# A change to a kernel

A Trainium2 kernel in Tile. Each change is traced through the code before it is run; then its result is given, and at the end why.

## The inputs

From the reference program:

~~~python
D_MODEL = 2048
BATCH = 1
SEQ = 256
DEPTH = 1
MEM_LEN = 256
BRANCH_W = D_MODEL // 2
N_BRANCH = 4
MOBA_HEADS = 8
MOBA_HEAD_DIM = BRANCH_W // MOBA_HEADS
MOBA_BLOCK = 256
MOBA_TOPK = 3
MOBA_Q_CHUNK = 16
CONV_WIDTH = 3
DSA_HEADS = 8
DSA_HEAD_DIM = BRANCH_W // DSA_HEADS
IDX_HEADS = 4
IDX_DIM = 64
DSA_TOPK_MAX = 256
DSA_Q_CHUNK = 64
MEM_HEADS = 4
MEM_HEAD_DIM = BRANCH_W // MEM_HEADS
EPS = 1e-6
SPLIT_SIZES = (BRANCH_W,) * 14 + (IDX_HEADS * IDX_DIM, IDX_DIM, IDX_HEADS) + (D_MODEL,) * N_BRANCH
IN_COLS = 14 * BRANCH_W + IDX_HEADS * IDX_DIM + IDX_DIM + IDX_HEADS + N_BRANCH * D_MODEL
kernel_name = 'hybrid_moba_conv_dsa_memory_gated'
_drawn_inputs = setup_inputs
def setup_inputs(seed: int = 0) -> dict:
    key = jax.random.key(seed)
    ks = jax.random.split(key, 11)
    f32 = jnp.float32
    x = jax.random.normal(ks[0], (BATCH, SEQ, D_MODEL), f32)
    mem = jax.random.normal(ks[1], (BATCH, MEM_LEN, D_MODEL), f32)
    ln_g = 1.0 + 0.02 * jax.random.normal(ks[2], (DEPTH, D_MODEL), f32)
    w_in = jax.random.normal(ks[3], (DEPTH, D_MODEL, IN_COLS), f32) * D_MODEL ** -0.5
    conv_w = jax.random.normal(ks[4], (DEPTH, CONV_WIDTH, BRANCH_W), f32) * CONV_WIDTH ** -0.5
    conv_b = 0.02 * jax.random.normal(ks[5], (DEPTH, BRANCH_W), f32)
    mem_ln_g = 1.0 + 0.02 * jax.random.normal(ks[6], (DEPTH, D_MODEL), f32)
    w_mem_kv = jax.random.normal(ks[7], (DEPTH, D_MODEL, 2 * BRANCH_W), f32) * D_MODEL ** -0.5
    w_branch = jax.random.normal(ks[8], (DEPTH, N_BRANCH, BRANCH_W, D_MODEL), f32) * BRANCH_W ** -0.5
    w_out = jax.random.normal(ks[9], (DEPTH, D_MODEL, D_MODEL), f32) * D_MODEL ** -0.5
    final_g = 1.0 + 0.02 * jax.random.normal(ks[10], (D_MODEL,), f32)
    return {'x': x, 'mem': mem, 'ln_g': ln_g, 'w_in': w_in, 'conv_w': conv_w, 'conv_b': conv_b,
            'mem_ln_g': mem_ln_g, 'w_mem_kv': w_mem_kv, 'w_branch': w_branch, 'w_out': w_out,
            'final_g': final_g}
def setup_inputs(seed=0):
    import zlib
    import numpy as np
    out = dict(_drawn_inputs(seed))
    spreads = {}
    factors = {'ln_g': 3.618, 'conv_b': 34.32, 'mem_ln_g': 24.45, 'final_g': 8.206}
    for name, (base, spread) in spreads.items():
        noise = np.random.default_rng([zlib.crc32(name.encode()), seed]).standard_normal(out[name].shape)
        drawn = base * np.exp(spread * noise) if base else spread * noise
        out[name] = __import__('jax').numpy.asarray(drawn.astype(out[name].dtype))
    for name, factor in factors.items():
        out[name] = (out[name] * factor).astype(out[name].dtype)
    return out
~~~

## The kernel

This version passes the check below. Lines that stand in the diff are not repeated here, as marked.

~~~python
import itertools
from contextlib import ExitStack
import concourse.bass as bass
import concourse.tile as tile
from concourse import mybir
from concourse.masks import make_identity
from concourse._compat import with_exitstack
F32 = mybir.dt.float32
F32R = mybir.dt.float32r
AF = mybir.ActivationFunctionType
ALU = mybir.AluOpType
AX = mybir.AxisListType
P = 128
T = 256
D = 2048
W = 1024
KC = D // P
NB = 512
EPS = 1e-6
NEG = -1e30
TAKEN = -3e38
TB = 256
A_Q, A_K, A_V, A_G = 0, W, 2 * W, 3 * W
C_B, C_C, C_H, C_G = 4 * W, 5 * W, 6 * W, 7 * W
S_Q, S_K, S_V, S_G = 8 * W, 9 * W, 10 * W, 11 * W
M_Q, M_G = 12 * W, 13 * W
# ... lines 27 to 54 stand in the diff
    g_m = const.tile([P, KC], F32, name="g_m")
    cw = const.tile([P, 3, 8], F32, name="cw")
    cb = const.tile([P, 8], F32, name="cb")
    nc.gpsimd.dma_start(out=g_x, in_=ln_g)
    nc.gpsimd.dma_start(out=g_m, in_=mem_ln_g)
    nc.gpsimd.dma_start(out=cw, in_=conv_w)
    nc.gpsimd.dma_start(out=cb, in_=conv_b)
    ident = const.tile([P, P], F32, name="ident")
    make_identity(nc, ident)
    warm = tmp.tile([P, 256], F32, name="sm", tag="sm")
    nc.vector.memset(warm, 0.0)
    table = const.tile([P, 2], F32, name="table")
    nc.vector.memset(table, 0.0)
    nc.scalar.activation(out=table[:, 0:1], in_=table[:, 0:1], func=AF.Copy, scale=table[:, 1:2])
    wp = bank("warm", "pp")
    for _ in range(5):
        nc.tensor.matmul(wp[:, 0:256], lhsT=warm[:, 128:256], rhs=warm, start=True, stop=True)
    mhalf = const.tile([P, 2], F32, name="mhalf")
    nc.gpsimd.memset(mhalf, -0.5)
    mask_a = const.tile([P, 384], F32, name="mask_a")
    nc.gpsimd.memset(mask_a, 0.0)
    nc.gpsimd.affine_select(out=mask_a[:, 0:128], in_=mask_a[:, 0:128], compare_op=ALU.is_ge,
                            fill=NEG, base=0, pattern=[[-1, 128]], channel_multiplier=1)
    nc.gpsimd.affine_select(out=mask_a[:, 128:384], in_=mask_a[:, 128:384], compare_op=ALU.is_ge,
                            fill=NEG, base=128, pattern=[[-1, 256]], channel_multiplier=1)
    def split(hi, lo, src):
        nc.scalar.copy(out=hi, in_=src)
# ... lines 82 to 88 stand in the diff
        c = src.shape[2]
        per, half = 4 * NB // w, 2 * NB // w
        for k0 in range(0, src.shape[1], per):
            raw = raw_tile(w)[:, :, :c]
            nc.sync.dma_start(out=raw, in_=src[:, k0:k0 + per])
            for h0 in range(0, per, half):
                hi, lo = parts_tiles(w, c)
                split(hi, lo, raw[:, h0:h0 + half])
                for k in range(half):
                    yield hi[:, k], lo[:, k], k0 + h0 + k
    def split_tokens(raw, k, g, dst):
        gs = g[:, k:k + 1]
        nc.scalar.activation(out=dst[:, 0], in_=raw, func=AF.Copy, scale=gs)
# ... lines 102 to 142 stand in the diff
        nc.scalar.activation(out=raw, in_=raw, func=AF.Square, accum_out=ss[:, t:t + 1])
    def inv_rms(ss, name):
        col = const.tile([P, 2], F32, name=name + "_col")
        nc.vector.tensor_scalar(ss, ss, 1.0 / D, EPS, op0=ALU.mult, op1=ALU.add)
        nc.gpsimd.tensor_tensor(out=col, in0=ss, in1=mhalf, op=ALU.pow)
        row = const.tile([P, T], F32, name=name + "_row")
        pr = bank("pr", "s")[:, :T]
        for t in range(2):
            nc.tensor.transpose(pr[:, t * P:(t + 1) * P], col[:, t:t + 1].to_broadcast([P, P]), ident)
        nc.vector.tensor_copy(out=row, in_=pr)
        return col, row
    def rows(r, n):
        return r.unsqueeze(1).to_broadcast([P, n, T])
# ... lines 156 to 194 stand in the diff
        return t
    def matmul3(o, a, b, start=True, stop=True, **kw):
        nc.tensor.matmul(o, lhsT=a[:, 0], rhs=b[:, 0], start=start, stop=False, **kw)
        nc.tensor.matmul(o, lhsT=a[:, 0], rhs=b[:, 1], start=False, stop=False, **kw)
# ... lines 199 to 206 stand in the diff
            s = bank("s", "s")[:, :384]
            nc.tensor.matmul(s[:, 0:128], lhsT=q[:, h, 0:128], rhs=k[:, h, 0:128], start=True, stop=True)
            matmul3(s[:, 128:384], in_parts(q[:, h, 128:256]), in_parts(k[:, h]))
            sm = tmp.tile([P, 384], F32, name="sm", tag="sm")
            nc.vector.scalar_tensor_tensor(out=sm, in0=s, scalar=scale, in1=mask, op0=ALU.mult, op1=ALU.add)
            st = tmp.tile([P, 3, 2], F32, name="st")
            pr = tmp.tile([P, 512], F32, name="pr")[:, :384]
            for t, cs in ((0, slice(0, 128)), (1, slice(128, 384))):
                nc.vector.tensor_reduce(out=st[:, 0, t:t + 1], in_=sm[:, cs], axis=AX.X, op=ALU.max, negate=True)
                nc.scalar.activation(out=pr[:, cs], in_=sm[:, cs], func=AF.Exp, bias=st[:, 0, t:t + 1],
                                     accum_out=st[:, 1, t:t + 1])
            nc.vector.reciprocal(st[:, 2], st[:, 1])
            for t, cs in ((0, slice(0, 128)), (1, slice(128, 384))):
                nc.vector.tensor_scalar(pr[:, cs], pr[:, cs], st[:, 2, t:t + 1], None, op0=ALU.mult)
            pp = bank("pp", "pp")[:, :384]
            for i in range(3):
                nc.tensor.transpose(pp[:, i * P:(i + 1) * P], pr[:, i * P:(i + 1) * P], ident)
            pt = pt_tile()
            split(pt[:, 0, 0:256], pt[:, 1, 0:256], pp[:, 0:256])
            last = pr[:, 256:384]
            nc.scalar.copy(out=last, in_=pp[:, 256:384])
            if h % 2 == 0:
                yp = halves(bank("yp", "yp"))
            hs = slice(h * P, (h + 1) * P)
            matmul3(yp[:, h % 2, :], in_parts(v[:, 0, hs]), pt[:, :, 0:256], stop=False, skip_group_check=True)
# ... lines 232 to 241 stand in the diff
            qk = [(in_parts(q[:, 2 * h + c]), in_parts(k[:, 2 * h + c])) for c in range(2)]
            for t in range(2):
                for c, (qc, kc) in enumerate(qk):
                    matmul3(s[:, t], qc[:, :, t * P:(t + 1) * P], kc, start=(c == 0), stop=(c == 1))
            st = tmp.tile([P, 3, 2], F32, name="st")
            nc.vector.tensor_reduce(out=st[:, 2], in_=s, axis=AX.X, op=ALU.max, negate=True)
            nc.vector.tensor_scalar(st[:, 0], st[:, 2], scale, None, op0=ALU.mult)
            pr = tmp.tile([P, 512], F32, name="pr").rearrange("p (t m) -> p t m", t=2)
            for t in range(2):
                nc.scalar.activation(out=pr[:, t], in_=s[:, t], func=AF.Exp, bias=st[:, 0, t:t + 1],
                                     scale=scale, accum_out=st[:, 1, t:t + 1])
            nc.vector.reciprocal(st[:, 2], st[:, 1])
            for t in range(2):
                nc.vector.tensor_scalar(pr[:, t], pr[:, t], st[:, 2, t:t + 1], None, op0=ALU.mult)
            pp = halves(bank("pp", "pp"))
            for t in range(2):
                for m in range(2):
                    nc.tensor.transpose(pp[:, m, t * P:(t + 1) * P], pr[:, t, m * P:(m + 1) * P], ident)
            pt = pt_tile().rearrange("p s (m t) -> p s m t", m=2)
            split(pt[:, 0], pt[:, 1], pp)
            yp = halves(bank("yp", "yp"))
            vm = [in_parts(v[:, m, h * 256:(h + 1) * 256]) for m in range(2)]
# ... lines 264 to 280 stand in the diff
        wp = bank("wp", "pp")
        for t in range(2):
            nc.tensor.transpose(wp[:, t * 68:(t + 1) * 68], ikw[:, t * P:(t + 1) * P], ident[0:68, 0:68])
        wi = const.tile([P, 2, 4], F32, name="wi")
        for t in range(2):
            nc.vector.tensor_scalar(wi[:, t], wp[:, t * 68 + 64:t * 68 + 68], 64 ** -0.5 * 4 ** -0.5, None,
                                    op0=ALU.mult)
        return iq, ikp, wi
    def indexer(iq, ikp, wi):
        mask = const.tile([P, 384], F32, name="mask_s")
        score = const.tile([P, 384], F32, name="score")
        m8 = const.tile([P, 8], F32, name="m8")
        for j in range(4):
            lg = bank("lg", "s")[:, :384]
            nc.tensor.matmul(lg[:, 0:128], lhsT=iq[:, j // 2, 0:128], rhs=ikp[:, j % 2, 0:128], start=True, stop=True)
            nc.tensor.matmul(lg[:, 128:384], lhsT=iq[:, j // 2, 128:256], rhs=ikp[:, j % 2], start=True, stop=True)
            rl = tmp.tile([P, 384], F32, name="sm", tag="sm")
            nc.scalar.activation(out=rl, in_=lg, func=AF.Relu)
            for t, cs in ((0, slice(0, 128)), (1, slice(128, 384))):
                w = wi[:, t, j:j + 1]
                if j == 0:
                    nc.vector.tensor_scalar(score[:, cs], rl[:, cs], w, 0.0, op0=ALU.mult, op1=ALU.add)
                else:
                    nc.vector.scalar_tensor_tensor(out=score[:, cs], in0=rl[:, cs], scalar=w, in1=score[:, cs],
                                                   op0=ALU.mult, op1=ALU.add)
        nc.vector.tensor_add(score, score, mask_a)
        for cs in (slice(0, 128), slice(128, 384)):
            for _ in range(TOPK // 8):
                nc.vector.max(out=m8, in_=score[:, cs])
                nc.vector.match_replace(out=score[:, cs], in_to_replace=m8, in_values=score[:, cs], imm_value=TAKEN)
        nc.vector.tensor_scalar(mask, score, -2e38, NEG, op0=ALU.is_gt, op1=ALU.mult)
# ... lines 312 to 344 stand in the diff
            n = 1 if k0 == 0 else 2
            for k in range(k0, k0 + 4, n):
                nc.sync.dma_start(out=xraw[:, k:k + n], in_=xT[:, k:k + n])
                for i in range(n):
                    nc.sync.dma_start(out=raw[:, k + i - k0], in_=src[:, k + i])
                for i in range(n):
# ... lines 351 to 366 stand in the diff
            raw = raw_tile(T)
            nc.sync.dma_start(out=raw, in_=memT[:, 8 * b:8 * b + 8])
            for k in range(8):
                split_tokens(raw[:, k], 8 * b + k, g_m, m_hl[b][:, k])
        else:
            square_sums(mem, b - 2, m_ss)
# ... lines 373 to 438 stand in the diff
            pp = halves(bank("pp", "s"))
            for i in range(2):
# ... lines 441 to 450 stand in the diff
    blocks = [(0, NB), (NB, NB), (2 * NB, NB), (3 * NB, 256), (3 * NB + 256, 256)]
    last = len(blocks) - 1
    ss = const.tile([P, 2, last + 1], F32, name="o_ss")
    pre = const.tile([P, 2], F32, name="o_pre")
    var = const.tile([P, 2], F32, name="o_var")
# ... lines 456 to 465 stand in the diff
            if n == last - 1:
                nc.vector.tensor_reduce(out=pre[:, t:t + 1], in_=ss[:, t, :last], axis=AX.X, op=ALU.add)
                nc.vector.tensor_scalar(pre[:, t:t + 1], pre[:, t:t + 1], 1.0 / D, EPS, op0=ALU.mult, op1=ALU.add)
            if n == last:
                nc.vector.tensor_scalar(var[:, t:t + 1], ss[:, t, n:], 1.0 / D, pre[:, t:t + 1], op0=ALU.mult,
                                        op1=ALU.add)
                nc.gpsimd.tensor_tensor(out=inv[:, t:t + 1], in0=var[:, t:t + 1], in1=mhalf[:, 0:1], op=ALU.pow)
                nc.vector.tensor_mul(o, o, fg[:, ns])
                for eng, cs in ((nc.vector, slice(0, 512)), (nc.scalar, slice(512, 1280)), (nc.vector, slice(1280, D))):
                    o = xr[t][:, cs]
                    if eng is nc.vector:
                        nc.vector.tensor_scalar(o, o, inv[:, t:t + 1], None, op0=ALU.mult)
                    else:
                        nc.scalar.activation(out=o, in_=o, func=AF.Copy, scale=inv[:, t:t + 1])
                    (nc.scalar if eng is nc.scalar else nc.sync).dma_start(out=out[t * P:(t + 1) * P, cs], in_=o)
def kernel(x, mem, ln_g, w_in, conv_w, conv_b, mem_ln_g, w_mem_kv, w_branch, w_out, final_g):
    import numpy as np
    import concourse.bacc as bacc
    from concourse.bass_utils import run_bass_kernel_spmd
    def columns(v):
        return v.reshape(-1, P).T
    def chunks(v):
        return v.reshape(-1, P, v.shape[1]).transpose(1, 0, 2)
    def blocks(v, c):
        return v.reshape(-1, P, v.shape[1] // c, c).transpose(2, 1, 0, 3)
    w, kv = w_in[0], w_mem_kv[0]
# ... lines 492 to 499 stand in the diff
        "w_branch": np.stack([blocks(v, NB) for v in w_branch[0]]), "w_out": blocks(w_out[0], NB),
        "final_g": final_g,
    }
    arrays = {f"in_{n}": np.ascontiguousarray(a) for n, a in arrays.items()}
    nc = bacc.Bacc("TRN2", target_bir_lowering=False, num_devices=1)
    args = [nc.dram_tensor(n, a.shape, mybir.dt.from_np(a.dtype), kind="ExternalInput").ap()
            for n, a in arrays.items()]
    args.append(nc.dram_tensor("out_0", (T, D), F32, kind="ExternalOutput").ap())
    with tile.TileContext(nc, schedule_with_timeline_sim=True) as tc:
        hybrid_kernel(tc, *args)
    r = run_bass_kernel_spmd(nc, [arrays], core_ids=[0])
    return r.results[0]["out_0"].reshape(x.shape)
~~~

## The check

Each version is built for the chip and then run in the instruction-level simulator with its race detector on. The run must end, and the outputs must be finite and agree with the reference within bounds. A version can fail by a data race, a semaphore race, a deadlock, NaN or inf, wrong values, a read of memory that it has not written, or a refusal by the build. The simulator fills memory that was never written with NaN and refuses most reads of bytes that still belong to an earlier tile. Tile gives a tile its slot at its first write; tiles of one tag take their slots in the order in which the code first writes them, while other ready work may be reordered; a deadlock over slots is found when the kernel is built. The race detector takes semaphore waits and drains, with what follows from them, as order. Queue order serves between TensorE's matmuls and transposes, except in the row-tile case below; on another engine it does not order a compute instruction's write after an earlier compute instruction's read, whatever the distance. It also counts as data races, when nothing orders them, two engines on one PSUM bank and 32-partition quadrant, reads included; two matmuls from different row tiles of one tiling mode into one bank and quadrant; and two Pool instructions in which different Q7 cores both read or both write the same 16 partitions, the cores being counted from each operand's start partition. A wait on an engine's compute instruction covers its earlier compute instructions. Most reads of SBUF or PSUM bytes last written under another tensor's name are refused, padding included.

## Change 1, to the kernel above

~~~diff
--- before.py
+++ after.py
@@ -27,28 +27,28 @@
 I_ALL = 14 * W
 N_IDX = 324
 R_0 = 14 * W + N_IDX
-SECTIONS = [(c, W) for c in (A_Q, A_K, A_G, C_B, C_C, C_H, C_G, S_Q, S_K, S_G, M_Q, M_G)]
+BR_A, BR_C, BR_S, BR_M = 0, 1, 2, 3
+SECTIONS = [(c, W) for c in (A_Q, A_K, A_V, A_G, C_B, C_C, C_H, C_G, S_Q, S_K, S_V, S_G, M_G)] + [(R_0, 4 * D)]
 FIRST = {}
 for _c, _n in SECTIONS:
-    FIRST[_c] = sum(n for c, n in SECTIONS if c < _c) // TB
-BR_A, BR_C, BR_S, BR_M = 0, 1, 2, 3
-V_S, V_A, GATES = 0, 2, 4
+    FIRST[_c] = sum(n for c, n in SECTIONS[:[c for c, _ in SECTIONS].index(_c)]) // NB
 TOPK = 64
 @with_exitstack
-def hybrid_kernel(ctx, tc, x, xT, mem, memT, ln_g, mem_ln_g, w_t, w_n, w_idx, conv_w, conv_b, w_mem_k, w_mem_v,
+def hybrid_kernel(ctx, tc, x, xT, mem, memT, ln_g, mem_ln_g, w_mq, w_n, w_idx, conv_w, conv_b, w_mem_k, w_mem_v,
                   w_branch, w_out, final_g, out):
     nc = tc.nc
     PS = bass.MemoryType.PSUM
     const = ctx.enter_context(tc.tile_pool(name="const", bufs=1))
     big = ctx.enter_context(tc.tile_pool(name="big", bufs=1))
-    rawp = ctx.enter_context(tc.tile_pool(name="rawp", bufs=3))
+    rawp = ctx.enter_context(tc.tile_pool(name="rawp", bufs=4))
     spl = ctx.enter_context(tc.tile_pool(name="spl", bufs=4))
     prt = ctx.enter_context(tc.tile_pool(name="prt", bufs=4))
     ptp = ctx.enter_context(tc.tile_pool(name="ptp", bufs=1))
     tmp = ctx.enter_context(tc.tile_pool(name="tmp", bufs=2))
     banks = ctx.enter_context(tc.tile_pool(name="banks", bufs=1, space=PS))
-    def bank(name, tag="acc"):
-        return banks.tile([P, NB], F32, name=name, tag=tag, bufs={"acc": 4, "s": 2}.get(tag, 1))
+    def bank(name, tag):
+        return banks.tile([P, NB], F32, name=name, tag=tag, bufs=1 if tag in ("pp", "yp") else 2)
+    turn = itertools.cycle("ab")
     def halves(b):
         return b.rearrange("p (n t) -> p n t", n=2)
     g_x = const.tile([P, KC], F32, name="g_x")
@@ -82,7 +82,7 @@
         nc.vector.tensor_sub(out=lo, in0=src, in1=hi.bitcast(F32))
     def raw_tile(c):
         return rawp.tile([P, 4 * NB], F32, name="raw", tag="raw").rearrange("p (k c) -> p k c", c=c)
-    def parts_tiles(w, c):
+    def parts_tiles(w=NB, c=NB):
         return [spl.tile([P, 2 * NB], F32R, name=n, tag=n).rearrange("p (k c) -> p k c", c=w)[:, :, :c]
                 for n in ("hi", "lo")]
     def split_weights(src, w):
@@ -102,41 +102,118 @@
         nc.vector.scalar_tensor_tensor(out=dst[:, 1], in0=raw, scalar=gs, in1=dst[:, 0].bitcast(F32),
                                        op0=ALU.mult, op1=ALU.subtract)
     def products_t(o, hi, lo, k, nk, act):
-        nc.tensor.matmul(o, lhsT=hi, rhs=act(k), start=(k == 0), stop=False)
-        nc.tensor.matmul(o[:, 1], lhsT=lo, rhs=act(k)[:, 0], start=False, stop=(k == nk - 1))
+        a = act(k)
+        nc.tensor.matmul(o, lhsT=hi, rhs=a[:, 0], start=(k == 0), stop=False)
+        nc.tensor.matmul(o, lhsT=hi, rhs=a[:, 1], start=False, stop=False)
+        nc.tensor.matmul(o, lhsT=lo, rhs=a[:, 0], start=False, stop=(k == nk - 1))
     def project_t(src, act):
         nk, c = src.shape[1:]
-        acc = [halves(bank("acc")) for _ in range(0, c, P)]
+        tag = next(turn)
+        acc = [bank("acc", tag)[:, :T] for _ in range(0, c, P)]
         for hi, lo, k in split_weights(src, TB):
             for j, c0 in enumerate(range(0, c, P)):
                 c1 = min(c0 + P, c)
                 products_t(acc[j][:c1 - c0], hi[:, c0:c1], lo[:, c0:c1], k, nk, act)
         return acc
-    def sum_t(dst, acc, row=None, rows=P):
+    def copy_t(dst, acc, rows=P):
         for j, a in enumerate(acc):
-            low = tmp.tile([P, T], F32, name="low")
-            nc.scalar.copy(out=low[:rows], in_=a[:rows, 1])
-            nc.vector.tensor_add(dst[:, j], a[:rows, 0], low[:rows])
-            if row is not None:
-                nc.vector.tensor_mul(dst[:, j], dst[:, j], row[:rows])
+            nc.scalar.copy(out=dst[:, j], in_=a[:rows])
     def products(o, ah, al, hi, lo, start, stop):
         nc.tensor.matmul(o, lhsT=ah, rhs=hi, start=start, stop=False)
         nc.tensor.matmul(o, lhsT=ah, rhs=lo, start=False, stop=False)
         nc.tensor.matmul(o, lhsT=al, rhs=hi, start=False, stop=stop)
-    def project(srcs, act, name, t_outer=False):
-        nk = srcs[0].shape[1]
-        acc = [[bank(name)[:, :src.shape[2]] for src in srcs] for t in range(2)]
-        parts = [split_weights(src, src.shape[2]) for src in srcs]
+    def project(src, act, name, t_outer=False):
+        nk, c = src.shape[1:]
+        tag = next(turn)
+        acc = [bank(name, tag)[:, :c] for t in range(2)]
+        parts = split_weights(src, c)
         if t_outer:
-            held = list(parts[0])
-            steps = ((p, t, 0) for t in range(2) for p in held)
+            held = list(parts)
+            steps = ((p, t) for t in range(2) for p in held)
         else:
-            steps = ((p, t, n) for k0 in range(0, nk, 4) for n in range(len(srcs))
-                     for p in itertools.islice(parts[n], 4) for t in range(2))
-        for (hi, lo, k), t, n in steps:
+            steps = ((p, t) for p in parts for t in range(2))
+        for (hi, lo, k), t in steps:
             a = act(k)[:, :, t * P:(t + 1) * P]
-            products(acc[t][n], a[:, 0], a[:, 1], hi, lo, k == 0, k == nk - 1)
+            products(acc[t], a[:, 0], a[:, 1], hi, lo, k == 0, k == nk - 1)
         return acc
+    def quarter(src, k0):
+        raw = raw_tile(NB)
+        nc.sync.dma_start(out=raw, in_=src[:, k0:k0 + 4])
+        return raw
+    def quarter_parts(raw):
+        for h in (0, 2):
+            hi, lo = parts_tiles()
+            split(hi, lo, raw[:, h:h + 2])
+            for i in range(2):
+                yield hi[:, i], lo[:, i], h + i
+    def sums_of(act, sums):
+        f = rawp.tile([P, 4 * NB], F32, name="f", tag="raw").rearrange("p (q k t) -> p q k t", q=2, t=T)
+        g = rawp.tile([P, 4 * NB], F32, name="g", tag="raw").rearrange("p (s k t) -> p s k t", s=4, t=P)
+        for i in range(2):
+            nc.vector.tensor_add(f[:, i], act(4 * i, 4)[:, :, 0].bitcast(F32), act(4 * i, 4)[:, :, 1].bitcast(F32))
+        a11, a21, a12, a22 = (f[:, i, :, t * P:(t + 1) * P] for i in range(2) for t in range(2))
+        nc.vector.tensor_add(g[:, 0], a21, a22)
+        nc.vector.tensor_sub(out=g[:, 1], in0=g[:, 0], in1=a11)
+        nc.vector.tensor_sub(out=g[:, 2], in0=a11, in1=a21)
+        nc.vector.tensor_sub(out=g[:, 3], in0=a12, in1=g[:, 1])
+        for i in range(4):
+            split(sums[:, i, :, 0], sums[:, i, :, 1], g[:, i])
+    def product(o, a, raw, start, stop):
+        for hi, lo, k in quarter_parts(raw):
+            al = a(k)
+            products(o, al[:, 0], al[:, 1], hi, lo, start and k == 0, stop and k == 3)
+    def plain(o, act, src, k0, start, stop):
+        for hi, lo, k in quarter_parts(quarter(src, k0)):
+            for t in range(2):
+                a = act(k0 + k)[:, :, t * P:(t + 1) * P]
+                products(o[t], a[:, 0], a[:, 1], hi, lo, start[t] and k == 0, stop and k == 3)
+    def part(nat, t, n):
+        return nat[:, t, n * NB:(n + 1) * NB]
+    def by_halves(srcs, act, sums, nat, done):
+        tag, other = next(turn), {"a": "b", "b": "a"}
+        other = other[tag]
+        (n00, n10), (n01, n11) = ([part(nat, t, n) for t in range(2)] for n in range(2))
+        def a(i, t):
+            return lambda k: act(4 * i + k)[:, :, t * P:(t + 1) * P]
+        def s(i):
+            return lambda k: sums[:, i, k]
+        b11, b12 = quarter(srcs[0], 0), quarter(srcs[1], 0)
+        m1 = bank("m1", tag)
+        product(m1, a(0, 0), b11, True, True)
+        nc.vector.tensor_sub(out=b11, in0=b12, in1=b11)
+        nc.scalar.copy(out=n00, in_=m1)
+        m5 = bank("m5", tag)
+        product(m5, s(0), b11, True, True)
+        b22 = quarter(srcs[1], 4)
+        nc.vector.tensor_sub(out=b11, in0=b22, in1=b11)
+        m6 = bank("m6", other)
+        product(m6, s(1), b11, True, True)
+        nc.vector.tensor_add(n01, m6, n00)
+        nc.vector.tensor_sub(out=b12, in0=b22, in1=b12)
+        m7 = bank("m7", tag)
+        product(m7, s(2), b12, True, True)
+        nc.vector.tensor_add(n10, m7, n01)
+        nc.vector.tensor_add(n01, m5, n01)
+        nc.vector.tensor_add(n11, m5, n10)
+        z = bank("z", other)
+        product(z, s(3), b22, True, False)
+        r = bank("r", other)
+        plain((z, r), act, srcs[1], 8, (False, True), False)
+        b21 = quarter(srcs[0], 4)
+        nc.vector.tensor_sub(out=b11, in0=b21, in1=b11)
+        y = bank("y", tag)
+        x = bank("x", tag)
+        product(x, a(1, 1), b11, True, False)
+        plain((z, r), act, srcs[1], 12, (False, False), True)
+        for t, (o, i) in enumerate(((n01, z), (n11, r))):
+            nc.vector.tensor_add(o, i, o)
+            done(t, 1, o, False)
+        product(y, a(1, 0), b21, True, False)
+        for k0 in (8, 12):
+            plain((y, x), act, srcs[0], k0, (False, False), k0 == 12)
+        for t, (o, i) in enumerate(((n00, y), (n10, x))):
+            nc.vector.tensor_add(o, i, o)
+            done(t, 0, o, False)
     def square_sums(src, t, ss):
         raw = rawp.tile([P, D], F32, name="raw", tag="raw")
         nc.sync.dma_start(out=raw, in_=src[t * P:(t + 1) * P])
@@ -156,39 +233,59 @@
     x_hl = big.tile([P, KC, 2, T], F32R, name="x_hl", tag="xhl")
     def x_act(k):
         return x_hl[:, k]
-    def w_sec(c0):
-        return [w_t[FIRST[c0] + b] for b in range(4)]
-    def to_heads(name, src, act, hook=None):
+    def columns(c0, nat, done, halved, srcs=None):
+        if srcs is None:
+            srcs = [w_n[FIRST[c0] + n] for n in range(2)]
+        if halved:
+            return by_halves(srcs, x_act, x_sums, nat, done)
+        for n in range(2):
+            acc = project(srcs[n], x_act, "r")
+            for t in range(2):
+                done(t, n, acc[t], True)
+    def nat_tile(name, tag="nat"):
+        return big.tile([P, 2, W], F32, name=name, tag=tag)
+    def kept(nat):
+        def done(t, n, src, psum):
+            if psum:
+                nc.scalar.copy(out=part(nat, t, n), in_=src)
+        return done
+    def through(nat, func):
+        def done(t, n, src, psum):
+            nc.scalar.activation(out=part(nat, t, n), in_=src, func=func)
+        return done
+    def times(nat, dst):
+        def done(t, n, src, psum):
+            nc.vector.tensor_mul(part(dst, t, n), src, part(dst, t, n))
+        return done
+    def transposed(nat, done):
+        for c in range(0, 8, 2):
+            pp = halves(bank("tp", "s"))
+            for i in range(2):
+                for t in range(2):
+                    nc.tensor.transpose(pp[:, i, t * P:(t + 1) * P], nat[:, t, (c + i) * P:(c + i + 1) * P], ident)
+            done(c, pp)
+    def to_heads(name, c0, halved):
         dst = big.tile([P, 8, T], F32, name=name, tag=name)
-        for b in range(4):
-            acc = project_t(src[b], act)
-            if hook is not None:
-                hook(b)
-            sum_t(dst[:, 2 * b:2 * b + 2], acc)
+        nat = nat_tile("n" + name)
+        columns(c0, nat, kept(nat), halved)
+        transposed(nat, lambda c, pp: nc.scalar.copy(out=dst[:, c:c + 2], in_=pp))
         return dst
-    def to_gate(c0):
-        dst = to_heads("gt", w_sec(c0), x_act)
-        for b in range(2):
-            s = dst[:, 4 * b:4 * b + 4]
-            nc.scalar.activation(out=s, in_=s, func=AF.Silu)
+    def to_values(c0, halved):
+        dst = nat_tile("vv", "vv")
+        columns(c0, dst, kept(dst), halved)
         return dst
-    def to_values(srcs, act, col=None):
-        dst = big.tile([P, 2, W], F32, name="vv", tag="vv")
-        for n in range(2):
-            acc = project([srcs[n]], act, "v")
-            for t in range(2):
-                d = dst[:, t, n * NB:(n + 1) * NB]
-                if col is None:
-                    nc.scalar.copy(out=d, in_=acc[t][0])
-                else:
-                    nc.vector.tensor_scalar(d, acc[t][0], col[:, t:t + 1], None, op0=ALU.mult)
-        return dst
-    def gate_y(yp, gt, y, c):
-        yt = tmp.tile([P, 2, T], F32, name="yt", tag="yt")
-        nc.vector.tensor_mul(yt, yp, gt[:, c:c + 2])
-        split(y[:, c:c + 2, 0], y[:, c:c + 2, 1], yt)
-    def y_parts():
-        return big.tile([P, 8, 2, T], F32R, name="y", tag="y")
+    def gated(gate, val):
+        y = big.tile([P, 8, 2, T], F32R, name="y", tag="y")
+        def done(c, pp):
+            yt = tmp.tile([P, 2, T], F32, name="yt", tag="yt")
+            nc.vector.tensor_mul(yt, pp, val[:, c:c + 2])
+            split(y[:, c:c + 2, 0], y[:, c:c + 2, 1], yt)
+        transposed(gate, done)
+        return y
+    def to_gate(c0, val, halved):
+        nat = nat_tile("gate")
+        columns(c0, nat, through(nat, AF.Silu), halved)
+        return gated(nat, val)
     def in_parts(src):
         t = prt.tile([P, 2, T], F32R, name="part", tag="part")[:, :, :src.shape[-1]]
         split(t[:, 0], t[:, 1], src)
@@ -199,8 +296,7 @@
         nc.tensor.matmul(o, lhsT=a[:, 1], rhs=b[:, 0], start=False, stop=stop, **kw)
     def pt_tile():
         return ptp.tile([P, 2, 512], F32R, name="pt", tag="pt")
-    def masked_attention(q, k, v, gt, mask):
-        y = y_parts()
+    def masked_attention(q, k, v, mask):
         scale = P ** -0.5
         yp = None
         for h in range(8):
@@ -232,10 +328,8 @@
             nc.tensor.matmul(yp[:, h % 2, 128:256], lhsT=v[:, 1, hs], rhs=last, start=False, stop=True,
                              skip_group_check=True)
             if h % 2 == 1:
-                gate_y(yp, gt, y, h - 1)
-        return y
-    def memory_attention(q, k, v, gt):
-        y = y_parts()
+                nc.scalar.copy(out=q[:, h - 1:h + 1], in_=yp)
+    def memory_attention(q, k, v):
         scale = 256 ** -0.5
         for h in range(4):
             s = halves(bank("s", "s"))
@@ -264,17 +358,15 @@
             for c in range(2):
                 for m in range(2):
                     matmul3(yp[:, c], vm[m][:, :, c * P:(c + 1) * P], pt[:, :, m], start=(m == 0), stop=(m == 1))
-            gate_y(yp, gt, y, 2 * h)
-        return y
+            nc.scalar.copy(out=q[:, 2 * h:2 * h + 2], in_=yp)
     def indexer_parts():
         acc = project_t(w_idx[:, :, 0:TB], x_act)
-        iq = const.tile([P, 2, T], F32, name="iq")
-        sum_t(iq, acc)
+        it = big.tile([P, 8, T], F32, name="it", tag="qt")
+        iq, ikp = it[:, 0:2], it[:, 2:4]
+        copy_t(iq, acc)
         acc = project_t(w_idx[:, :, TB:], x_act)
-        ikw = const.tile([68, 1, T], F32, name="ikw")
-        sum_t(ikw, acc, rows=68)
-        ikw = ikw[:, 0]
-        ikp = const.tile([P, 2, T], F32, name="ikp")
+        copy_t(it[0:68, 4:5], acc, rows=68)
+        ikw = it[0:68, 4]
         nc.gpsimd.memset(ikp, 0.0)
         nc.gpsimd.dma_start(out=ikp[0:64, 0], in_=ikw[0:64])
         nc.gpsimd.dma_start(out=ikp[64:128, 1], in_=ikw[0:64])
@@ -312,33 +404,31 @@
         nc.vector.tensor_tensor(out=mask, in0=mask, in1=mask_a, op=ALU.min)
         return mask
     state = {"merged": None}
-    def merge_branch(b, y, after=None):
+    def gate_columns(b, j, halved):
+        sig = nat_tile("sig")
+        columns(None, sig, through(sig, AF.Sigmoid), halved, [w_n[FIRST[R_0] + 4 * b + 2 * j + n] for n in range(2)])
+        return sig
+    def merge(b, j, sig, y, after=None):
         first = state["merged"] is None
         if first:
             state["merged"] = big.tile([P, 2, D], F32, name="merged", tag="m16a")
         merged = state["merged"]
-        for j in range(2):
-            sig = big.tile([P, 2, W], F32, name="sig", tag="m16b")
-            for i in range(2):
-                acc = project([w_n[GATES + 4 * b + 2 * j + i]], x_act, "r")
-                for t in range(2):
-                    nc.scalar.activation(out=sig[:, t, i * NB:(i + 1) * NB], in_=acc[t][0], func=AF.Sigmoid)
-            for i in range(2):
-                n = 2 * j + i
-                acc = project([w_branch[b, n]], lambda k: y[:, k], "w")
-                for t in range(2):
-                    m = merged[:, t, n * NB:(n + 1) * NB]
-                    g = sig[:, t, i * NB:(i + 1) * NB]
-                    if first:
-                        nc.vector.tensor_mul(m, acc[t][0], g)
-                    else:
-                        nc.vector.tensor_mul(g, acc[t][0], g)
-                        nc.vector.tensor_add(m, m, g)
-                if after is not None:
-                    after(n, merged)
-    def first_columns(c0, dst):
-        src = w_t[FIRST[c0]:FIRST[c0] + 2].rearrange("b p k c -> p k b c")
-        outs = [halves(bank("first", tag)) for tag in ("acc", "acc", "s", "s")]
+        for i in range(2):
+            n = 2 * j + i
+            acc = project(w_branch[b, n], lambda k: y[:, k], "w")
+            for t in range(2):
+                m = merged[:, t, n * NB:(n + 1) * NB]
+                g = part(sig, t, i)
+                if b == BR_M:
+                    nc.vector.tensor_mul(m, acc[t], g)
+                else:
+                    nc.vector.tensor_mul(g, acc[t], g)
+                    nc.vector.tensor_add(m, m, g)
+            if after is not None:
+                after(n, merged)
+    def first_columns(dst):
+        src = w_mq[0:2].rearrange("b p k c -> p k b c")
+        outs = [bank("first", tag)[:, :T] for tag in "aabb"]
         xraw = big.tile([P, KC, T], F32, name="xraw", tag="m16b")
         for k0 in range(0, KC, 4):
             raw = raw_tile(NB).rearrange("p k (b c) -> p k b c", b=2)
@@ -351,16 +441,16 @@
                     if (k + i) % 2 == 0:
                         hi, lo = parts_tiles(NB, NB)
                     split_tokens(xraw[:, k + i], k + i, g_x, x_hl[:, k + i])
-                    h, l = hi[:, (k + i) % 2], lo[:, (k + i) % 2]
-                    split(h, l, raw[:, k + i - k0].rearrange("p b c -> p (b c)"))
+                    h, lw = hi[:, (k + i) % 2], lo[:, (k + i) % 2]
+                    split(h, lw, raw[:, k + i - k0].rearrange("p b c -> p (b c)"))
                     for j in range(4):
                         js = slice(j * P, (j + 1) * P)
-                        products_t(outs[j], h[:, js], l[:, js], k + i, KC, x_act)
-        sum_t(dst[:, 0:4], outs)
+                        products_t(outs[j], h[:, js], lw[:, js], k + i, KC, x_act)
+        copy_t(dst[:, 0:4], outs)
     x_ss = const.tile([P, 2], F32, name="x_ss")
     m_ss = const.tile([P, 2], F32, name="m_ss")
     q = big.tile([P, 8, T], F32, name="qt", tag="qt")
-    first_columns(M_Q, q)
+    first_columns(q)
     m_hl = [big.tile([P, 8, 2, T], F32R, name=n, tag=n) for n in ("m16a", "m16b")]
     def load_mem(b):
         if b in (0, 1):
@@ -373,66 +463,73 @@
     def m_act(k):
         return m_hl[k // 8][:, k % 8]
     for b in range(2, 4):
-        acc = project_t(w_sec(M_Q)[b], x_act)
+        acc = project_t(w_mq[b], x_act)
         load_mem(b - 2)
-        sum_t(q[:, 2 * b:2 * b + 2], acc)
-    for t in range(2):
-        square_sums(x, t, x_ss)
-    x_col, x_row = inv_rms(x_ss, "x")
-    nc.vector.tensor_mul(q, q, rows(x_row, 8))
-    for b in (2, 3):
-        load_mem(b)
+        copy_t(q[:, 2 * b:2 * b + 2], acc)
+    norm = {}
     def normalize(b):
         ks = slice(4 * b, 4 * b + 4)
         xn = rawp.tile([P, 4 * NB], F32, name="xn", tag="raw")[:, :4 * T].rearrange("p (k t) -> p k t", t=T)
         nc.vector.tensor_add(xn, x_hl[:, ks, 0].bitcast(F32), x_hl[:, ks, 1].bitcast(F32))
-        nc.vector.tensor_mul(xn, xn, rows(x_row, 4))
+        nc.vector.tensor_mul(xn, xn, rows(norm["x_row"], 4))
         split(x_hl[:, ks, 0], x_hl[:, ks, 1], xn)
-    k = to_heads("kt", w_mem_k, m_act, normalize)
+    def x_norm():
+        norm["x_row"] = inv_rms(x_ss, "x")[1]
+        nc.vector.tensor_mul(q, q, rows(norm["x_row"], 8))
+    beside = {0: [lambda: square_sums(x, 0, x_ss)], 1: [lambda: square_sums(x, 1, x_ss), x_norm],
+              2: [lambda: normalize(0), lambda: load_mem(2)], 3: [lambda: normalize(1), lambda: load_mem(3)]}
+    k = big.tile([P, 8, T], F32, name="kt", tag="kt")
+    for b in range(4):
+        acc = project_t(w_mem_k[b], m_act)
+        for step in beside[b]:
+            step()
+        copy_t(k[:, 2 * b:2 * b + 2], acc)
     m_col, m_row = inv_rms(m_ss, "m")
     nc.vector.tensor_mul(k, k, rows(m_row, 8))
-    v = to_values([w_mem_v[0], w_mem_v[1]], m_act, m_col)
-    gt = to_gate(M_G)
-    y = memory_attention(q, k, v, gt)
-    idx = indexer_parts()
-    merge_branch(BR_M, y)
-    mask_s = indexer(*idx)
-    q = to_heads("qt", w_sec(S_Q), x_act)
-    k = to_heads("kt", w_sec(S_K), x_act)
-    v = to_values([w_n[V_S], w_n[V_S + 1]], x_act)
-    gt = to_gate(S_G)
-    y = masked_attention(q, k, v, gt, mask_s)
-    merge_branch(BR_S, y)
-    q = to_heads("qt", w_sec(A_Q), x_act)
-    k = to_heads("kt", w_sec(A_K), x_act)
-    v = to_values([w_n[V_A], w_n[V_A + 1]], x_act)
-    gt = to_gate(A_G)
-    y = masked_attention(q, k, v, gt, mask_a)
-    merge_branch(BR_A, y)
-    cc = to_heads("qt", w_sec(C_C), x_act)
+    v = nat_tile("vv", "vv")
+    for n in range(2):
+        acc = project(w_mem_v[n], m_act, "v")
+        normalize(2 + n)
+        for t in range(2):
+            nc.vector.tensor_scalar(part(v, t, n), acc[t], m_col[:, t:t + 1], None, op0=ALU.mult)
+    x_sums = big.tile([P, 4, 4, 2, P], F32R, name="x_sums", tag="m16b")
+    sums_of(lambda k0, n: x_hl[:, k0:k0 + n], x_sums)
+    memory_attention(q, k, v)
+    def finish(b, gate, val, halved, after=None):
+        y = to_gate(gate, val, False) if gate is not None else val
+        for j in range(2):
+            merge(b, j, gate_columns(b, j, halved), y, after)
+    finish(BR_M, M_G, q, True)
+    mask_s = indexer(*indexer_parts())
+    q = to_heads("qt", S_Q, True)
+    k = to_heads("kt", S_K, True)
+    v = to_values(S_V, True)
+    masked_attention(q, k, v, mask_s)
+    finish(BR_S, S_G, q, True)
+    q = to_heads("qt", A_Q, True)
+    k = to_heads("kt", A_K, True)
+    v = to_values(A_V, True)
+    masked_attention(q, k, v, mask_a)
+    finish(BR_A, A_G, q, True)
+    uu = nat_tile("uu", "vv")
+    columns(C_C, uu, kept(uu), True)
+    nat = nat_tile("ch")
+    columns(C_H, nat, times(nat, uu), True)
     u = big.tile([P, 8, T + 2], F32, name="u", tag="kt")
     nc.gpsimd.memset(u[:, :, 0:2], 0.0)
-    for b in range(4):
-        acc = project_t(w_sec(C_H)[b], x_act)
-        us, cs = u[:, 2 * b:2 * b + 2, 2:], cc[:, 2 * b:2 * b + 2]
-        sum_t(us, acc)
-        nc.vector.tensor_mul(us, us, cs)
+    transposed(uu, lambda c, pp: nc.scalar.copy(out=u[:, c:c + 2, 2:], in_=pp))
+    cc = big.tile([P, 8, T], F32, name="cc", tag="qt")
     for c in range(8):
         o = cc[:, c]
         nc.vector.tensor_scalar(o, u[:, c, 2:], cw[:, 2, c:c + 1], cb[:, c:c + 1], op0=ALU.mult, op1=ALU.add)
         for i in (1, 0):
             nc.vector.scalar_tensor_tensor(out=o, in0=u[:, c, i:i + T], scalar=cw[:, i, c:c + 1], in1=o,
                                            op0=ALU.mult, op1=ALU.add)
-    bt = to_heads("vv", w_sec(C_B), x_act)
-    for b in range(2):
-        s = slice(4 * b, 4 * b + 4)
-        nc.vector.tensor_mul(bt[:, s], bt[:, s], cc[:, s])
-    gt = to_gate(C_G)
-    y = y_parts()
-    for b in range(2):
-        s = slice(4 * b, 4 * b + 4)
-        nc.vector.tensor_mul(bt[:, s], bt[:, s], gt[:, s])
-        split(y[:, s, 0], y[:, s, 1], bt[:, s])
+    bg = nat_tile("bg", "vv")
+    columns(C_G, bg, through(bg, AF.Silu), True)
+    nat = nat_tile("cb")
+    columns(C_B, nat, times(nat, bg), True)
+    y = gated(bg, cc)
     mt = big.tile([P, KC, 2, T], F32R, name="mt", tag="xhl")
     def parts_of(n, merged):
         for c in range(4 * n, 4 * n + 4, 2):
@@ -441,10 +538,10 @@
                 for t in range(2):
                     nc.tensor.transpose(pp[:, i, t * P:(t + 1) * P], merged[:, t, (c + i) * P:(c + i + 1) * P], ident)
             split(mt[:, c:c + 2, 0], mt[:, c:c + 2, 1], pp)
-    merge_branch(BR_C, y, after=parts_of)
+    finish(BR_C, None, y, True, after=parts_of)
     xr = [big.tile([P, D], F32, name=f"xr{t}", tag=tag) for t, tag in ((0, "qt"), (1, "kt"))]
     fg = big.tile([P, D], F32, name="fg", tag="vv")
-    junk = big.tile([P, 2, NB], F32, name="junk", tag="gt")
+    junk = big.tile([P, 2, NB], F32, name="junk", tag="nat")
     for t in range(2):
         nc.gpsimd.dma_start(out=xr[t], in_=x[t * P:(t + 1) * P])
     nc.gpsimd.dma_start(out=fg, in_=final_g.partition_broadcast(P))
@@ -456,10 +553,10 @@
     inv = const.tile([P, 2], F32, name="o_inv")
     for n, (c0, c) in enumerate(blocks):
         ns = slice(c0, c0 + c)
-        acc = project([w_out[c0 // NB][:, :, c0 % NB:c0 % NB + c]], lambda k: mt[:, k], "o", t_outer=(n == last))
+        acc = project(w_out[c0 // NB][:, :, c0 % NB:c0 % NB + c], lambda k: mt[:, k], "o", t_outer=(n == last))
         for t in range(2):
             o = xr[t][:, ns]
-            nc.vector.tensor_add(o, acc[t][0], o)
+            nc.vector.tensor_add(o, acc[t], o)
             nc.scalar.activation(out=junk[:, t, :c], in_=o, func=AF.Square, accum_out=ss[:, t, n:n + 1])
             if n < last:
                 nc.vector.tensor_mul(o, o, fg[:, ns])
@@ -492,8 +589,8 @@
     arrays = {
         "x": x[0], "xT": chunks(x[0].T), "mem": mem[0], "memT": chunks(mem[0].T),
         "ln_g": columns(ln_g[0]), "mem_ln_g": columns(mem_ln_g[0]),
-        "w_t": np.concatenate([blocks(w[:, c:c + n], TB) for c, n in SECTIONS]),
-        "w_n": np.concatenate([blocks(w[:, c:c + n], NB) for c, n in ((S_V, W), (A_V, W), (R_0, 4 * D))]),
+        "w_mq": blocks(w[:, M_Q:M_Q + W], TB),
+        "w_n": np.concatenate([blocks(w[:, c:c + n], NB) for c, n in SECTIONS]),
         "w_idx": chunks(w[:, I_ALL:I_ALL + N_IDX]),
         "conv_w": conv_w[0].reshape(3, 8, P).transpose(2, 0, 1), "conv_b": columns(conv_b[0]),
         "w_mem_k": blocks(kv[:, :W], TB), "w_mem_v": blocks(kv[:, W:], NB),
~~~

### Trace

1. Hunks in order.
- Header: `SECTIONS` extended and without `M_Q`, `FIRST` counted in 512-column blocks, `w_t` replaced by `w_mq`, `rawp` 3 to 4 slots, PSUM tags become `a`, `b`, `s` (2 each) and `pp`, `yp` (1 each).
- Projections: `products_t` sums three products in one 256-column region; `copy_t` replaces `sum_t`; `project` takes one source; new `quarter`, `sums_of`, `by_halves`.
- Head builders: token-major `nat` tile, then `transposed`; `gated` replaces `gate_y`.
- Attention writes `yp` into `q`; the indexer operands move into `it`, tag `qt`.
- `merge`, `first_columns`, the order of `normalize`, `x_sums` (tag `m16b`), the conv branch, `junk` tag and host arrays.

2. Weight indices. The sections before `M_G` are 12 of 1024 columns, so `FIRST[M_G]` = 24 and `FIRST[R_0]` = 26. The host concatenates `blocks(..., NB)` in that same order. The last gate block is 26+12+2+1 = 41, of 42 blocks. `M_Q` comes from `w_mq`, four blocks of 256: blocks 0 and 1 in `first_columns`, 2 and 3 in the loop. The key order of the dict matches the signature.

3. Banks: 2+2+2+1+1 = 8, each 2 KiB, which is exactly PSUM. `first_columns` takes a, a, b, b; `project_t` and `project` take at most two of one tag.

4. Is the seven-product algebra right? The generator gives a11 (chunks 0-3, t=0), a21 (0-3, t=1), a12 (4-7, t=0), a22 (4-7, t=1). So g0 = a21+a22, g1 = g0-a11, g2 = a11-a21, g3 = a12-g1. `b11` becomes T1 = b12-b11, then T2 = b22-T1, then b21-T2; `b12` becomes T3 = b22-b12. n01 = m6+m1 = U2; n10 = m7+U2 = U3; n01 = U2+m5; n11 = U3+m5. Then n01 gains g3·b22, n10 gains a22·(b21-T2), n00 gains a12·b21. Expanding, C12 = U2+P5+P3, C22 = U3+P5, C21 = U3+a22(b21-T2), C11 = P1+P2. All four agree. Chunks 8-15 come through `plain`: z is t=0 and r is t=1 of source 1; y and x are the same for source 0.

5. Accumulation flags. z starts in its product with k=0; `plain` passes (False, True), so r starts at chunk 8. x and y both start in `product`, and `plain` adds with False. Stops fall at chunk 15. Each group has its own bank, so no start clears another group's bits; the Trainium skill's PSUM page puts the clear at the whole bank per written quadrant.

6. Can the bank slots lock? Tag `tag` sees m1, m5, m7, x, y by first write, with x before y despite the calls. m7 needs m1, freed by `nc.scalar.copy(out=n00, in_=m1)`. x needs m5 or m7 free; their readers, the adds to n10, n01 and n11, need only m6 and m7. `other` sees m6, z, r; m6 is freed by the add to n01. The next call swaps tags and waits only on finished adds. No cycle.

7. Raw slots. b11, b12, b22 and chunk quarter 8 fill four. b21 waits for b12, last read in m7's product. Quarter 12 can take the slot of b22 or of quarter 8, both finished by earlier products. `sums_of` holds two slots. Closed.

8. In `sums_of`, f is 2·4·256 = 2048 elements and g is 4·4·128 = 2048, both one raw slot. `x_sums` is 4·4·2·128 = 4096 words, as large as `m_hl[1]`, whose last readers are the `w_mem_v` projections before it. It is filled for i = 0..3 before any halved call.

9. Is every chunk of `x_hl` normalized before `x_sums`? `normalize(0)` and `(1)` run at b=2, 3, after `x_norm` at b=1; `normalize(2 + n)` covers 2 and 3. `x_norm` multiplies `q` after all `copy_t` into `q`. The memory projections use `m_act`, so partly normalized x is never multiplied.

10. Tag `qt`: q, `it`, q, q, cc, xr0. In `it`, rows 0-3 and partitions 0-67 of row 4 are written before the padded copies and transposes read them; the memset and both DMAs fill rows 2-3. The S `q` is first written after the indexer's last `iq` read in the code.

11. Attention overwriting `q`: at h=1 rows 0 and 1 are written, after both heads' scores; later heads read rows 2 and up. Memory head h writes rows 2h and 2h+1, which it alone reads. The last trips write 6 and 7. The full tile then serves as `val` in `gated`.

12. In-place hooks. `through` rewrites n01 and n11 after their final add; nothing later in `by_halves` reads them, and n00, n10 are separate halves. `kept` skips SBUF sources, already in place. `times` multiplies `uu` or `bg`, both complete from the preceding `columns`.

13. Conv: `u` gets columns 2..257 from `transposed(uu)` and zeros in 0..1. `bg` takes `vv` after those transposes; `gated(bg, cc)` gives silu(G)·B·conv. `merged` starts at `BR_M`, the first `finish`, hence no unwritten read.

14. `mt` shares one slot with `x_hl`, while `parts_of` for n=0 precedes the j=1 gate reads. Does that lock? The j=1 `gate_columns` uses tags a, b, raw, hi, lo and nat; nat is freed by the merge multiplies. None needs `mt` or an `s` bank, so those matmuls can go ahead and free `x_hl`. Only `s` banks queue behind the delayed split.

15. Space in bytes. big: 32768+8192+8256+16384+16384+8192+8192+16384 = 114752. rawp 32768, spl 32768, prt 8192, ptp 4096, tmp 2·5664 = 11328. const about 7840, now without iq, ikw, ikp. Total 211744 against about 208 KiB (the skill's SBUF page: 224 KiB less 16 KiB). About 1.2 KB remains; the net growth is 8192-5120-2048 = 1024.

16. Operand rules. Each new Vector add reads at most one PSUM tensor (`m6`, `n00`), all start at partition 0, and Pool touches only SBUF. Matmul outputs are at most 512 columns. Differences in fp32 are split into hi and lo afterwards, so error grows only modestly, and index selection avoids `by_halves`.

17. Forecast: a pass. The riskiest access is the in-place reuse of `b11` across three products; tracked dependencies on one tile order each `tensor_sub` after the split that reads it, and x's product reads the last form. Residual risks are the tight space sum and the `mt` slot.

Verdict before the run: it passes the check (chance of passing: 85 in 100).

### Result

The version passed the check. It also gave the right result on a Trainium2 chip.

## Why change 1 passed

A near version deadlocked:

~~~text
DeadlockException: Deadlock detected!
Tile it_3093 (needed by I-3166, InstMemset from kernel.py::366) is waiting for a slot of tag 'qt' of pool 'big' (bufs=1); all of that tag's slots are held by qt_116.
Tile gate_2064 (needed by I-2203, InstActivation from kernel.py::250) is waiting for a slot of tag 'nat' of pool 'big' (bufs=1); all of that tag's slots are held by sig_1783.
Tile hi_2459 (needed by I-2461, InstTensorCopy from kernel.py::81) is waiting for a slot of tag 'hi' (without tag= or offset=, a tile's tag is its name) of pool 'spl' (bufs=4); all of that tag's slots are held by hi_2387, hi_2403, hi_2421, hi_2437.
[cut]
~~~

From that version to this one (the hunks that bear on the fault; 2 others are left out):

~~~diff
--- before.py
+++ after.py
@@ -493,9 +497,7 @@
     memory_attention(q, k, v)
     def finish(b, gate, val, halved, after=None):
-        sig = gate_columns(b, 0, False)
         y = to_gate(gate, val, False) if gate is not None else val
-        merge(b, 0, sig, y, after)
-        sig = gate_columns(b, 1, halved)
-        merge(b, 1, sig, y, after)
+        for j in range(2):
+            merge(b, j, gate_columns(b, j, halved), y, after)
     finish(BR_M, M_G, q, True)
     mask_s = indexer(*indexer_parts())
~~~

The easiest place to break is the `nat` slot (bufs=1), shared by the gate tile and `sig`. In `finish`, `y = to_gate(gate, val, False) if gate is not None else val` now runs first: the gate tile is written, transposed into `y` and released. Only then does `merge(b, j, gate_columns(b, j, halved), y, after)` write `sig`, which the merge's last reads release before the next j's `sig` is written: the multiplies for `BR_M`, the adds `nc.vector.tensor_add(m, m, g)` for the other branches.

The near version ran `sig = gate_columns(b, 0, False)` before `to_gate`. `sig` then held the slot until `merge(b, 0, sig, y, after)`, which needs `y`, which needs the gate tile, which needs that slot. The message says this: `gate_2064` waits for tag `nat`, held by `sig_1783`. Tile's rule that first writes of one tag follow code order forbids the gate from going first.

The other waits are likely consequences. `it_3093` waits on `qt_116`, which the `gated` multiply still has to read as `val`; the `hi` tiles likely belong to projections stuck behind the same slot. The message is cut, so that last link is not shown. Two other hunks of that step are not printed; the printed waits name no PSUM bank.

The trace in hindsight. The forecast was right, but no step tested the deciding order, gate tile before `sig` on `nat`. Step 14 came nearest, with "nat is freed by the merge multiplies", and applied it only to j=1 of the conv branch, where no gate tile is made. That phrase is also inexact: in the conv branch `nc.vector.tensor_add(m, m, g)` is the last reader of `sig`, so the adds free `nat`; the order stays sound. Step 6 is false in "need only m6 and m7": the adds also read `m5`, and `n00` copied from `m1`; the chain stays acyclic. The other counts hold: 42 blocks, 8 banks, 211744 bytes with about 1,200 left, growth 1024. The result settles the space and `mt` doubts of step 17. No step rested on left-out lines.

To carry over. When a change puts two tiles on one single-slot tag, list their first writes in code order and check that the earlier tile's last reader needs nothing computed from the later one.
